# A change to a kernel

A Trainium2 kernel in raw Bass. Each change is traced through the code before it is run; then its result is given, and at the end why.

## The inputs

From the reference program:

~~~python
D_MODEL = 1024
BATCH = 1
SEQ = 1024
DEPTH = 1
N_META = 16
D_RNN = 1280
LRU_BLOCKS = 10
LRU_BLOCK = D_RNN // LRU_BLOCKS
CONV_WIDTH = 4
LRU_C = 8.0
N_HEADS = 8
HEAD_DIM = 128
KV_RANK = 256
IDX_HEADS = 8
IDX_DIM = 64
TOPK_MAX = 256
Q_BLOCK = 128
D_FF = 4 * D_MODEL
DEEPNORM_ALPHA = (2.0 * DEPTH) ** 0.25
DEEPNORM_BETA = (8.0 * DEPTH) ** -0.25
LN_EPS = 1e-5
NEG_INF = -1e30
IN_SPLITS = (D_RNN, D_RNN, N_HEADS * HEAD_DIM, KV_RANK, IDX_HEADS * IDX_DIM, IDX_DIM, IDX_HEADS, D_MODEL, D_MODEL)
D_IN = sum(IN_SPLITS)
kernel_name = "hybrid_rglru_dsa_gated_deepnorm"
_drawn_inputs = setup_inputs
def setup_inputs(seed: int = 0) -> dict:
    key = jax.random.key(seed)
    ks = jax.random.split(key, 32)
    f32 = jnp.float32
    def nrm(k, shape, scale):
        return jax.random.normal(k, shape, f32) * scale
    u = jax.random.uniform(ks[10], (DEPTH, D_RNN), f32, 0.9, 0.999)
    a0 = u ** (1.0 / LRU_C)
    lam = jnp.log(a0) - jnp.log1p(-a0)
    return {
        "x": nrm(ks[0], (BATCH, SEQ, D_MODEL), 1.0),
        "meta_tokens": nrm(ks[1], (N_META, D_MODEL), 1.0),
        "ln_in_g": 1.0 + nrm(ks[2], (D_MODEL,), 0.02),
        "ln_in_b": nrm(ks[3], (D_MODEL,), 0.02),
        "w_in": nrm(ks[4], (DEPTH, D_MODEL, D_IN), D_MODEL ** -0.5),
        "conv_w": nrm(ks[5], (DEPTH, CONV_WIDTH, D_RNN), CONV_WIDTH ** -0.5),
        "conv_b": nrm(ks[6], (DEPTH, D_RNN), 0.02),
        "w_rg_a": nrm(ks[7], (DEPTH, LRU_BLOCKS, LRU_BLOCK, LRU_BLOCK), LRU_BLOCK ** -0.5),
        "b_rg_a": nrm(ks[8], (DEPTH, D_RNN), 0.02),
        "w_rg_x": nrm(ks[9], (DEPTH, LRU_BLOCKS, LRU_BLOCK, LRU_BLOCK), LRU_BLOCK ** -0.5),
        "b_rg_x": nrm(ks[11], (DEPTH, D_RNN), 0.02),
        "lru_lambda": lam,
        "kv_norm_g": 1.0 + nrm(ks[12], (DEPTH, KV_RANK), 0.02),
        "w_uk": nrm(ks[13], (DEPTH, N_HEADS, KV_RANK, HEAD_DIM), KV_RANK ** -0.5),
        "w_uv": nrm(ks[14], (DEPTH, N_HEADS, KV_RANK, HEAD_DIM), KV_RANK ** -0.5),
        "w_branch_a": nrm(ks[15], (DEPTH, D_RNN, D_MODEL), D_RNN ** -0.5),
        "w_branch_b": nrm(ks[16], (DEPTH, N_HEADS * HEAD_DIM, D_MODEL), (N_HEADS * HEAD_DIM) ** -0.5),
        "w_out": nrm(ks[17], (DEPTH, D_MODEL, D_MODEL), D_MODEL ** -0.5 * DEEPNORM_BETA),
        "ln1_g": 1.0 + nrm(ks[18], (DEPTH, D_MODEL), 0.02),
        "ln1_b": nrm(ks[19], (DEPTH, D_MODEL), 0.02),
        "w_up": nrm(ks[20], (DEPTH, D_MODEL, D_FF), D_MODEL ** -0.5),
        "b_up": nrm(ks[21], (DEPTH, D_FF), 0.02),
        "w_down": nrm(ks[22], (DEPTH, D_FF, D_MODEL), D_FF ** -0.5 * DEEPNORM_BETA),
        "b_down": nrm(ks[23], (DEPTH, D_MODEL), 0.02),
        "ln2_g": 1.0 + nrm(ks[24], (DEPTH, D_MODEL), 0.02),
        "ln2_b": nrm(ks[25], (DEPTH, D_MODEL), 0.02),
    }
def setup_inputs(seed=0):
    import zlib
    import numpy as np
    out = dict(_drawn_inputs(seed))
    spreads = {}
    factors = {'meta_tokens': 3.285,
     'conv_b': 2.818,
     'b_rg_a': 200.0,
     'b_rg_x': 64.0,
     'kv_norm_g': 8.0,
     'ln1_g': 2.785,
     'ln1_b': 2.688,
     'b_up': 4.592,
     'b_down': 19.037,
     'ln2_g': 23.186,
     'ln2_b': 22.849,
     'w_rg_a': 3.266}
    for name, (base, spread) in spreads.items():
        noise = np.random.default_rng([zlib.crc32(name.encode()), seed]).standard_normal(out[name].shape)
        drawn = base * np.exp(spread * noise) if base else spread * noise
        out[name] = __import__('jax').numpy.asarray(drawn.astype(out[name].dtype))
    for name, factor in factors.items():
        out[name] = (out[name] * factor).astype(out[name].dtype)
    return out
~~~

## The kernel

This version passes the check below. Parts that the changes do not touch are left out, as marked.

~~~python
from contextlib import ExitStack
import concourse.bass as bass
from concourse import mybir
F32 = mybir.dt.float32
F32R = mybir.dt.float32r
I32 = mybir.dt.int32
BF16 = mybir.dt.bfloat16
ALU = mybir.AluOpType
ACT = mybir.ActivationFunctionType
AX_X = mybir.AxisListType.X
P = 128
D = 1024
KC = D // P
S = 1024
META = 16
T = S + META
NT = S // P
D_RNN = 1280
NB = D_RNN // P
HEADS = 8
RANK = 256
RC = RANK // P
IDX_HEADS = 8
IDX_DIM = 64
N_KW = IDX_DIM + IDX_HEADS
TOPK = 256
# ... lines 27 to 29 left out
NEG = -1e30
ALPHA = 2.0 ** 0.25
SCALE = float(P) ** -0.5
IDX_SCALE = IDX_HEADS ** -0.5 * IDX_DIM ** -0.5
N_PROJ = 2 * NB + 3 * KC
X_LRU, G_LRU, Q_T, GATE_A, GATE_B = 0, NB, 2 * NB, 2 * NB + KC, 2 * NB + 2 * KC
N_KVQ = RC + IDX_HEADS * IDX_DIM // P + 1
PASSES = ((0, 0), (0, 1), (1, 0))
KEYS = [META + P * (i + 1) for i in range(NT)]
# ... lines 39 to 42 left out
MB_OFF = [sum(KEYS[:i]) for i in range(NT)]
MB_LEN = sum(KEYS)
# ... lines 45 to 55 left out
def f32(ap):
    return ap.bitcast(F32)
class Kit:
    spent = []
    def __init__(self, nc, stage):
        self.nc, self.stage, self.ctx = nc, stage, ExitStack()
# ... lines 62 to 66 left out
    def sb(self, name, shape, dt=F32):
        return self.ctx.enter_context(self.nc.sbuf_tensor(f"{self.stage}_{name}", shape, dt))
    def ps(self, name, shape, dt=F32):
        return self.ctx.enter_context(self.nc.psum_tensor(f"{self.stage}_{name}", shape, dt))
    def sem(self, name):
        self.spent.append(self.nc.alloc_semaphore(name=f"{self.stage}_{name}"))
        return self.spent[-1]
    def block(self):
        return self.ctx.enter_context(self.nc.Block())
def recycle(nc):
    nc.clear_and_free_semaphores(Kit.spent)
    nc.all_engine_barrier()
    Kit.spent.clear()
def refine_rsqrt(dve, var, sd, rs, tmp):
    dve.reciprocal(rs, sd)
    dve.drain()
    dve.scalar_tensor_tensor(out=tmp, in0=rs, scalar=rs, in1=var, op0=ALU.mult, op1=ALU.mult)
    dve.drain()
    dve.tensor_scalar(tmp, tmp, -0.5, 1.5, ALU.mult, ALU.add)
# ... lines 86 to 197 stand in the diff
    ps = k.ps("ps", [P, 2, 3, 512])
    w_loaded = [k.sem("w_loaded0"), k.sem("w_loaded1")]
    w_high = k.sem("w_high_ready")
    w_low = k.sem("w_low_ready")
    mm_done = k.sem("mm_done")
    evicted = k.sem("evicted")
    stored = [k.sem("stored0"), k.sem("stored1")]
    block = k.block()
# ... lines 206 to 220 left out
    if store_to is not None:
        @block.gpsimd
        def _(pool):
            with pool.Fori(0, bodies) as j:
                for s in range(2):
                    pool.wait_ge(evicted, 2 * j + (s + 1))
                    pool.dma_start(store_to(2 * j + s), out_of(s, None)).then_inc(stored[s], 16)
            for s in range(2):
                pool.wait_ge(stored[s], 16 * bodies)
    @block.scalar
    def _(act):
        def split_high(j, s, first):
            act.wait_ge(w_loaded[s], 16 * j + 16)
            if not first:
                act.wait_ge(mm_done, 2 * j + (s - 1))
            act.activation(w[0][:, s], raw[:, s], ACT.Copy).then_inc(w_high, 1)
        def evict(t, s, stores_before, func):
            act.wait_ge(mm_done, t + 1)
            if store_to is not None and stores_before is not None:
                act.wait_ge(stored[s], 16 * stores_before)
# ... lines 241 to 268 left out
    def _(dve):
        def split_low(t, s):
            dve.wait_ge(w_high, t + 1)
            dve.tensor_tensor(w[1][:, s], raw[:, s], f32(w[0][:, s]), ALU.subtract).then_inc(w_low, 1)
# ... lines 273 to 281 left out
    def _(pe):
# ... lines 283 to 294 left out
        with pe.Fori(1, bodies) as j:
            tile(2 * j, 0, False)
            tile(2 * j + 1, 1, False)
        if n_tiles % 2:
            tile(n_tiles - 1, 0, False)
def stage_project_kvq(nc, io, hT, kvq):
    with Kit(nc, "pkv") as k:
        stage_project(nc, k, hT, io["w_kvq"], N_KVQ,
                      lambda s, t: kvq[:, bass.ds(t, 1), :].rearrange("p a n -> p (a n)"), None)
def stage_keys(nc, io, kvq, ctok, cT, kT2, widx):
    with Kit(nc, "keys") as k:
        ident = k.sb("ident", [P, P])
        g = k.sb("g", [P, RANK])
        eps = k.sb("eps", [P, 1])
        stats = k.sb("stats", [P, 6])
        mv = k.sb("mv", [P, NT + 1, 2])
        ms = k.sb("ms", [P, NT + 1])
        sq = k.sb("sq", [P, 2, RANK])
        sd = k.sb("sd", [P, NT + 1, 2])
        rs = k.sb("rs", [P, NT + 1, 2])
        tok = k.sb("tok", [P, 2, RANK + P])
        ps_in = k.ps("ps_in", [P, 2, 512])
        ps_out = k.ps("ps_out", [P, 2, 512])
        consts, id0, id_ready, eps_ready = (k.sem(x) for x in ("consts", "id0", "id_ready", "eps_ready"))
        t_in, sq_ready, var_ready, sd_ready, tok_ready, tok_high, tok_low, t_out, out_high, out_low = (
            k.sem(x) for x in ("t_in", "sq_ready", "var_ready", "sd_ready", "tok_ready", "tok_high", "tok_low",
                               "t_out", "out_high", "out_low"))
        block = k.block()
        N = NT + 1
        @block.sync
        def _(sp):
            sp.dma_start(g[:, :], io["kv_norm_g"].partition_broadcast(P)).then_inc(consts, 16)
        @block.gpsimd
        def _(pool):
            pool.memset(ident[:, :], 0.0).then_inc(id0, 1)
            pool.wait_ge(id0, 1)
            pool.affine_select(out=ident[:, :], in_=ident[:, :], compare_op=ALU.not_equal, fill=1.0,
                               base=0, pattern=[[-1, P]], channel_multiplier=1).then_inc(id_ready, 1)
        @block.tensor
        def _(pe):
            pe.wait_ge(id_ready, 1)
# ... lines 336 to 344 left out
            for j in range(N):
# ... lines 346 to 350 left out
                pe.transpose(ps_in[0:n, j % 2, RANK:RANK + N_KW], kvq[0:N_KW, N_KVQ - 1, at:at + n],
                             ident[0:N_KW, 0:N_KW]).then_inc(t_in, 1)
# ... lines 353 to 356 left out
        def _(act):
            act.wait_ge(eps_ready, 1)
            def split_high(j):
                at, n = key_chunk(j)
                act.wait_ge(tok_ready, j + 1)
                act.activation(ctok[0][0:n, j, :], tok[0:n, j % 2, 0:RANK], ACT.Copy).then_inc(tok_high, 1)
                act.wait_ge(t_out, j + 1)
                act.activation(cT[0][:, :, at:at + n], ps_out[:, j % 2, 0:RANK].rearrange(
                    "p (c n) -> p c n", c=RC)[:, :, 0:n], ACT.Copy)
                act.activation(kT2[0][:, at:at + n], ps_out[:, j % 2, RANK:RANK + n], ACT.Copy).then_inc(out_high, 1)
            for j in range(N):
                at, n = key_chunk(j)
                act.wait_ge(t_in, j + 1)
                act.activation(sq[0:n, j % 2, :], ps_in[0:n, j % 2, 0:RANK], ACT.Square, scale=RANK ** -0.5,
                               accum_out=ms[0:n, j:j + 1]).then_inc(sq_ready, 1)
                act.wait_ge(sq_ready, j + 1)
                act.wait_ge(var_ready, j + 1)
                act.activation(sd[0:n, j, 0:1], ms[0:n, j:j + 1], ACT.Sqrt, bias=eps[0:n, :])
                act.activation(sd[0:n, j, 1:2], mv[0:n, j, 1:2], ACT.Sqrt, bias=eps[0:n, :]).then_inc(sd_ready, 1)
                if j >= 1:
                    split_high(j - 1)
            split_high(N - 1)
        @block.vector
        def _(dve):
            dve.memset(eps[:, :], EPS).then_inc(eps_ready, 1)
            dve.wait_ge(consts, 16)
            def split_low(j):
                at, n = key_chunk(j)
                dve.wait_ge(tok_high, j + 1)
                dve.tensor_tensor(ctok[1][0:n, j, :], tok[0:n, j % 2, 0:RANK], f32(ctok[0][0:n, j, :]),
                                  ALU.subtract).then_inc(tok_low, 1)
# ... lines 388 to 390 left out
                dve.tensor_tensor(kT2[1][:, at:at + n], ps_out[:, j % 2, RANK:RANK + n], f32(kT2[0][:, at:at + n]),
                                  ALU.subtract).then_inc(out_low, 1)
            for j in range(N):
# ... lines 394 to 398 left out
                dve.bn_aggr(mv[0:n, j, :], stats[0:n, :]).then_inc(var_ready, 1)
                dve.wait_ge(sd_ready, j + 1)
                dve.reciprocal(rs[0:n, j, :], sd[0:n, j, :])
                if j >= 1:
                    dve.tensor_scalar(widx[0:n, j - 1, :], ps_in[0:n, j % 2, RANK + IDX_DIM:RANK + N_KW], IDX_SCALE,
                                      None, ALU.mult)
                dve.drain()
                dve.scalar_tensor_tensor(out=tok[0:n, j % 2, 0:RANK], in0=ps_in[0:n, j % 2, 0:RANK],
                                         scalar=rs[0:n, j, 0:1], in1=g[0:n, :], op0=ALU.mult, op1=ALU.mult)
                dve.tensor_scalar(tok[0:n, j % 2, RANK:RANK + IDX_DIM], kcols, mv[0:n, j, 0:1], rs[0:n, j, 1:2],
                                  ALU.subtract, ALU.mult)
                dve.tensor_scalar(tok[0:n, j % 2, RANK + IDX_DIM:RANK + P], kcols, mv[0:n, j, 0:1], rs[0:n, j, 1:2],
                                  ALU.subtract, ALU.mult).then_inc(tok_ready, 1)
                if j >= 1:
                    split_low(j - 1)
            split_low(N - 1)
def stage_indexer(nc, kvq, kT2, widx, scores):
    with Kit(nc, "idx") as k:
        qs = k.sb("qs", [P, IDX_HEADS, S], F32R)
        qh = k.sb("qh", [P, S], F32R)
        relu = k.sb("relu", [P, 2, T])
        ps = k.ps("ps", [P, 2, 3, 512])
        q_high, q_low, logits, relu_ready, summed, tri = (
            k.sem(x) for x in ("q_high", "q_low", "logits", "relu_ready", "summed", "tri"))
        stacked = [k.sem(f"stacked{m}") for m in range(IDX_HEADS // 2)]
        block = k.block()
        M = IDX_HEADS // 2
        @block.sync
        def _(sp):
            for m in range(M):
                sp.wait_ge(q_low, m + 1)
                for e in range(2):
                    rows = slice(64 * e, 64 * e + 64)
                    sp.dma_start(f32(qs[0:64, 2 * m + e, :]), f32(qh[rows, :])).then_inc(stacked[m], 16)
                    sp.dma_start(f32(qs[64:P, 2 * m + e, :]), kvq[rows, RC + m, META:T]).then_inc(stacked[m], 16)
        work = [(i, h) for i in range(1, NT) for h in range(IDX_HEADS)]
        @block.scalar
        def _(act):
            for m in range(M):
                if m >= 1:
                    act.wait_ge(stacked[m - 1], 64)
                act.activation(qh[:, :], kvq[:, RC + m, META:T], ACT.Copy).then_inc(q_high, 1)
            for n, (i, h) in enumerate(work):
                act.wait_ge(logits, n + 1)
                if n >= 2:
                    act.wait_ge(summed, n - 1)
                for q, (at, w) in enumerate(pieces(KEYS[i])):
                    last = act.activation(relu[:, n % 2, at:at + w], ps[:, n % 2, q, 0:w], ACT.Relu)
                last.then_inc(relu_ready, 1)
        @block.vector
        def _(dve):
            for m in range(M):
                dve.wait_ge(q_high, m + 1)
                dve.tensor_tensor(kvq[:, RC + m, META:T], kvq[:, RC + m, META:T], f32(qh[:, :]),
                                  ALU.subtract).then_inc(q_low, 1)
            for n, (i, h) in enumerate(work):
                dve.wait_ge(relu_ready, n + 1)
                if n >= 1:
                    dve.wait_ge(summed, n)
                sc = scores[:, SC_OFF[i]:SC_OFF[i] + KEYS[i]]
                if h == 0:
                    dve.tensor_scalar(sc, relu[:, n % 2, 0:KEYS[i]], widx[:, i, 0:1], None,
                                      ALU.mult).then_inc(summed, 1)
                else:
                    dve.scalar_tensor_tensor(out=sc, in0=relu[:, n % 2, 0:KEYS[i]], scalar=widx[:, i, h:h + 1],
                                             in1=sc, op0=ALU.mult, op1=ALU.add).then_inc(summed, 1)
        @block.gpsimd
        def _(pool):
            for i in range(1, NT):
                pool.wait_ge(summed, IDX_HEADS * i)
                at = SC_OFF[i] + KEYS[i] - P
                pool.affine_select(out=scores[:, at:at + P], in_=scores[:, at:at + P], compare_op=ALU.is_ge,
                                   fill=NEG, base=0, pattern=[[-1, P]], channel_multiplier=1).then_inc(tri, 1)
            pool.wait_ge(tri, NT - 1)
        @block.tensor
        def _(pe):
            for n, (i, h) in enumerate(work):
                if i == 1:
                    pe.wait_ge(stacked[h // 2], 64)
                if n >= 2:
                    pe.wait_ge(relu_ready, n - 1)
                for part in range(2):
                    for q, (at, w) in enumerate(pieces(KEYS[i])):
                        last = pe.matmul(ps[:, n % 2, q, 0:w], qs[:, h, P * i:P * i + P],
                                         kT2[part][:, at:at + w], start=(part == 0), stop=(part == 1))
                last.then_inc(logits, 1)
N_SEL = NT - 1
def tile_scores(scores, i):
    return scores[:, SC_OFF[i]:SC_OFF[i] + KEYS[i]]
def select_setup(dve, scores, sel, junk):
    for i in range(1, NT):
        dve.tensor_scalar(tile_scores(junk, i), tile_scores(scores, i), 0.0, 0.0, ALU.is_ge, ALU.add,
                          accum_out=sel["count"][:, i - 1:i])
# ... lines 492 to 499 left out
    dve.tensor_scalar(sel["sign"][:, :], sel["count"][:, :], float(TOPK), None, ALU.is_ge)
    dve.drain()
    dve.tensor_scalar(sel["sign"][:, :], sel["sign"][:, :], 2.0, -1.0, ALU.mult, ALU.add)
    dve.drain()
    for i in range(1, NT):
        dve.tensor_scalar(tile_scores(scores, i), tile_scores(scores, i), sel["sign"][:, i - 1:i], None, ALU.mult)
    dve.drain()
def select_bit(dve, scores, sel, junk):
    dve.tensor_tensor(sel["cand"][:, :], sel["found"][:, :], sel["bit"][:, :], ALU.bitwise_or)
    dve.drain()
    for i in range(1, NT):
        dve.tensor_scalar(tile_scores(junk, i), tile_scores(scores, i), f32(sel["cand"][:, i - 1:i]), 0.0,
                          ALU.is_ge, ALU.add, accum_out=sel["count"][:, i - 1:i])
    dve.tensor_scalar(sel["bit"][:, :], sel["bit"][:, :], 1, None, ALU.logical_shift_right)
    dve.drain()
    dve.tensor_tensor(sel["more"][:, :], sel["count"][:, :], sel["rank"][:, :], ALU.is_ge)
# ... lines 516 to 541 stand in the diff
        stage = k.sb("stage", [P, 2, T])
        work = k.sb("work", [P, 3, T])
        junk = k.sb("junk", [P, SC_LEN], BF16)
        sel = {n: k.sb(n, [P, N_SEL], I32 if n in ("found", "bit", "cand", "neg", "more") else F32)
               for n in ("count", "rank", "rank_neg", "sign", "thr", "left", "found", "bit", "cand", "neg", "more")}
        def vector_work(dve, split_low):
            split_low(0, 0)
            split_low(1, 1)
            select_setup(dve, scores, sel, junk)
            with dve.Fori(1, 17) as j:
# ... lines 552 to 561 stand in the diff
                      vector_work, lambda t: (ACT.Gelu_apprx_tanh if G_LRU <= t < Q_T else
                                              ACT.Sigmoid if t >= GATE_A else ACT.Copy))
    with Kit(nc, "tri") as k:
        done = k.sem("done")
        zero = k.sem("zero")
        block = k.block()
        @block.gpsimd
        def _(pool):
            pool.memset(maskb[:, 0:KEYS[0]], 0.0).then_inc(zero, 1)
            pool.wait_ge(zero, 1)
            for i in range(NT):
                at = MB_OFF[i] + KEYS[i] - P
                pool.affine_select(out=maskb[:, at:at + P], in_=maskb[:, at:at + P], compare_op=ALU.is_ge,
                                   fill=NEG, base=0, pattern=[[-1, P]], channel_multiplier=1).then_inc(done, 1)
            pool.wait_ge(done, NT)
# ... lines 577 to 582 left out
def stage_latent_weights(nc, io, wuk, wuv):
    with Kit(nc, "wuq") as k:
        raw = k.sb("raw", [P, 2, HEADS * RANK])
        loaded, high, low = k.sem("loaded"), k.sem("high"), k.sem("low")
        block = k.block()
        @block.sync
        def _(sp):
            sp.dma_start(raw[:, 0, :], io["w_uk"]).then_inc(loaded, 16)
            sp.dma_start(raw[:, 1, :], io["w_uv"]).then_inc(loaded, 16)
        @block.scalar
        def _(act):
            act.wait_ge(loaded, 32)
            for s, w in enumerate((wuk, wuv)):
                act.activation(w[0][:, :], raw[:, s, :], ACT.Copy).then_inc(high, 1)
        @block.vector
        def _(dve):
            for s, w in enumerate((wuk, wuv)):
                dve.wait_ge(high, s + 1)
                dve.tensor_tensor(w[1][:, :], raw[:, s, :], f32(w[0][:, :]), ALU.subtract).then_inc(low, 1)
            dve.wait_ge(low, 2)
def stage_absorb(nc, io, g, wuk, lat):
    with Kit(nc, f"abs{g}") as k:
        raw = k.sb("raw", [P, 2, GQ])
        q = [k.sb("q_high", [P, 2, GQ], F32R), k.sb("q_low", [P, 2, GQ], F32R)]
        ps = k.ps("ps", [P, 4, 512])
        loaded = [k.sem("loaded0"), k.sem("loaded1")]
        q_high, q_low, done, high, low = (k.sem(x) for x in ("q_high", "q_low", "done", "high", "low"))
        block = k.block()
        at = META + GQ * g
        @block.sync
        def _(sp):
            for h in range(HEADS):
                if h >= 2:
                    sp.wait_ge(q_low, h - 1)
                sp.dma_start(raw[:, h % 2, :], io["projT"][Q_T + h, :, at:at + GQ]).then_inc(loaded[h % 2], 16)
# ... lines 618 to 657 left out
def stage_attend(nc, g, ctok, cT, maskb, lat):
    with Kit(nc, f"att{g}") as k:
        ident = k.sb("ident", [P, P])
# ... lines 661 to 664 left out
        U = len(units)
        top = k.sb("top", [P, U])
        bias = k.sb("bias", [P, U])
# ... lines 668 to 676 left out
        block = k.block()
# ... lines 678 to 693 left out
        def _(pool):
            pool.memset(ident[:, :], 0.0).then_inc(id0, 1)
            pool.wait_ge(id0, 1)
            pool.affine_select(out=ident[:, :], in_=ident[:, :], compare_op=ALU.not_equal, fill=1.0,
                               base=0, pattern=[[-1, P]], channel_multiplier=1).then_inc(id_ready, 1)
# ... lines 699 to 758 left out
        def _(act):
# ... lines 760 to 773 left out
            for u in range(U):
# ... lines 775 to 783 left out
                act.activation(prob[:, u % 2, 0:n], masked[:, u % 2, 0:n], ACT.Exp, bias=bias[:, u:u + 1],
                               scale=SCALE, accum_out=total[:, u:u + 1]).then_inc(exped, 1)
# ... lines 786 to 827 left out
def stage_expand(nc, io, g, wuv, lat):
    with Kit(nc, f"exp{g}") as k:
# ... lines 830 to 832 left out
        stored = [k.sem("stored0"), k.sem("stored1")]
        block = k.block()
# ... lines 835 to 846 left out
        def _(act):
            for h in range(HEADS):
                act.wait_ge(done, h + 1)
                if h >= 2:
                    act.wait_ge(stored[h % 2], 16 * (h // 2))
                act.activation(out[:, h % 2, :], ps[:, h % 2, :], ACT.Copy).then_inc(ready, 1)
        @block.sync
        def _(sp):
            for h in range(HEADS):
                sp.wait_ge(ready, h + 1)
                sp.dma_start(io["oT"][h, :, GQ * g:GQ * g + GQ], out[:, h % 2, :]).then_inc(stored[h % 2], 16)
            for s in range(2):
                sp.wait_ge(stored[s], 16 * (HEADS // 2))
PARAMS = ("conv0", "conv1", "conv2", "conv3", "conv_b", "b_a", "b_x", "lam")
PAD = 3
def stage_recurrent(nc, io):
    with Kit(nc, "lru") as k:
        par = k.sb("par", [P, len(PARAMS), NB])
        rate = k.sb("rate", [P, NB])
        tmp = k.sb("tmp", [P, 6, NB])
# ... lines 867 to 878 left out
        root = k.sb("root", [P, T])
# ... lines 880 to 884 left out
        loaded = [k.sem("loaded0"), k.sem("loaded1")]
        gelu_loaded = [k.sem("gelu_loaded0"), k.sem("gelu_loaded1")]
        stored = [k.sem("stored0"), k.sem("stored1")]
# ... lines 888 to 903 left out
        block = k.block()
# ... lines 905 to 977 left out
        def _(pool):
            def step(n, s, i):
                pool.wait_ge(gate_ready, n + 1)
                if not before(n, 1):
                    pool.wait_ge(input_ready, n)
                pool.tensor_tensor(gated[:, :], gate[:, :], conv[:, s, :], ALU.mult).then_inc(x_gated, 1)
            loop(pool, step)
# ... lines 985 to 1101 left out
            def split_low(b, s):
                dve.wait_ge(high, b + 1)
                dve.tensor_tensor(xs[1][:, s, :], conv[:, s, :], f32(xs[0][:, s, :]), ALU.subtract)
                dve.tensor_tensor(w[1][:, s, :], wraw[:, s, :], f32(w[0][:, s, :]), ALU.subtract).then_inc(low, 1)
# ... lines 1106 to 1140 left out
def stage_branch(nc, io, mixed):
    with Kit(nc, "bra") as k:
# ... lines 1143 to 1152 left out
        x_high, x_low, w_high, w_low, done, ready, high, low = (
            k.sem(n) for n in ("x_high_ready", "x_low_ready", "w_high_ready", "w_low_ready", "done",
                               "ready", "high", "low"))
        block = k.block()
# ... lines 1157 to 1232 left out
def stage_out(nc, io, mixed, acc):
    with Kit(nc, "out") as k:
# ... lines 1235 to 1238 left out
        gain, shift, bd = (k.sb(n, [P, D]) for n in ("gain", "shift", "bd"))
        ident = k.sb("ident", [P, P])
        stats = k.sb("stats", [P, 2, 6])
        mv = k.sb("mv", [P, 2])
        eps, var, sd, rs, tmp = (k.sb(n, [P, 1]) for n in ("eps", "var", "sd", "rs", "tmp"))
# ... lines 1244 to 1251 left out
        block = k.block()
        def psum_of(t):
            return psT[:, t % 2].rearrange("p b (c n) -> p (b c) n", c=4)
        def columns(t):
            return slice(P * t, P * t + P)
# ... lines 1257 to 1269 left out
        def _(pool):
            pool.memset(ident[:, :], 0.0).then_inc(id0, 1)
            pool.wait_ge(id0, 1)
            pool.affine_select(out=ident[:, :], in_=ident[:, :], compare_op=ALU.not_equal, fill=1.0,
                               base=0, pattern=[[-1, P]], channel_multiplier=1).then_inc(id_ready, 1)
        @block.scalar
        def _(act):
            def split_high(t):
                act.wait_ge(transposed, t + 1)
                act.activation(mixed[0][:, :, columns(t)], psum_of(t), ACT.Copy).then_inc(high, 1)
# ... lines 1280 to 1289 left out
        def _(dve):
            def split_low(t):
                dve.wait_ge(high, t + 1)
                dve.tensor_tensor(mixed[1][:, :, columns(t)], psum_of(t), f32(mixed[0][:, :, columns(t)]),
                                  ALU.subtract).then_inc(low, 1)
# ... lines 1295 to 1331 left out
            def transpose(t):
                pe.wait_ge(x1_ready, t + 1)
                if t >= 2:
                    pe.wait_ge(low, t - 1)
                for c in range(KC):
                    last = pe.transpose(psum_of(t)[:, c, :], x1[:, t % 2, P * c:P * c + P], ident[:, :])
                last.then_inc(transposed, 1)
# ... lines 1339 to 1355 left out
FG = 2
NG = NF // FG
def stage_mlp(nc, io, xT, acc):
    with Kit(nc, "mlp") as k:
# ... lines 1360 to 1366 left out
        gain, shift = hid[:, 0, :], hid[:, 1, :]
        stats = k.sb("stats", [P, NT, 2, 6])
        mv = k.sb("mv", [P, NT, 2])
        eps = k.sb("eps", [P, 1])
        var, sd, rs, tmp = (k.sb(n, [P, NT]) for n in ("var", "sd", "rs", "tmp"))
# ... lines 1372 to 1379 left out
        var_ready, sd_ready, normalised, gained, ready, stored = (k.sem(n) for n in (
            "var_ready", "sd_ready", "normalised", "gained", "ready", "stored"))
        block = k.block()
# ... lines 1383 to 1429 left out
        def _(act):
# ... lines 1431 to 1440 left out
            def hidden(g, s, f):
# ... lines 1442 to 1444 left out
                act.activation(hid[:, f, :].rearrange("p (b n) -> p b n", b=2), ps_u[:, f], ACT.Relu,
                               bias=bu[:, bass.ds(FG * g + f, 1)]).then_inc(rectified, 1)
# ... lines 1447 to 1465 left out
        def _(pool):
            pool.wait_ge(ln_loaded, 32)
            for t in range(NT):
                pool.wait_ge(normalised, t + 1)
                pool.tensor_tensor(acc[:, t, :], acc[:, t, :], gain, ALU.mult).then_inc(gained, 1)
        @block.vector
        def _(dve):
# ... lines 1473 to 1487 left out
            def add(g, t):
# ... lines 1489 to 1512 left out
            def statistics(t):
# ... lines 1514 to 1520 left out
            def normalise(t):
                dve.wait_ge(sd_ready, t + 1)
                refine_rsqrt(dve, var[:, t:t + 1], sd[:, t:t + 1], rs[:, t:t + 1], tmp[:, t:t + 1])
                dve.tensor_scalar(acc[:, t, :], acc[:, t, :], mv[:, t, 0:1], rs[:, t:t + 1], ALU.subtract,
                                  ALU.mult).then_inc(normalised, 1)
            def shift_tile(t):
                dve.wait_ge(gained, t + 1)
                dve.tensor_tensor(acc[:, t, :], acc[:, t, :], shift, ALU.add).then_inc(ready, 1)
# ... lines 1529 to 1568 left out
            down_half(NG - 1, 1)
def build_program(nc, io):
    Kit.spent.clear()
    with Kit(nc, "all") as a:
        maskb = a.sb("maskb", [P, MB_LEN], BF16)
        ctok = [a.sb("ctok_high", [P, NT + 1, RANK], F32R), a.sb("ctok_low", [P, NT + 1, RANK], F32R)]
# ... lines 1575 to 1582 stand in the diff
                    kvq = q.sb("kvq", [P, N_KVQ, T])
                    stage_project_kvq(nc, io, hT, kvq)
                    kT2 = [q.sb("kT2_high", [P, T], F32R), q.sb("kT2_low", [P, T], F32R)]
                    widx = q.sb("widx", [P, NT, IDX_HEADS])
                    stage_keys(nc, io, kvq, ctok, cT, kT2, widx)
                    stage_indexer(nc, kvq, kT2, widx, scores)
                stage_project_select(nc, io, hT, scores, maskb)
        recycle(nc)
        with Kit(nc, "atn") as t:
            lat = [t.sb("lat_high", [P, RC * HEADS, GQ], F32R), t.sb("lat_low", [P, RC * HEADS, GQ], F32R)]
            wuk = [t.sb("wuk_high", [P, HEADS * RANK], F32R), t.sb("wuk_low", [P, HEADS * RANK], F32R)]
            wuv = [t.sb("wuv_high", [P, HEADS * RANK], F32R), t.sb("wuv_low", [P, HEADS * RANK], F32R)]
            stage_latent_weights(nc, io, wuk, wuv)
            for g in range(NT // GROUP):
                stage_absorb(nc, io, g, wuk, lat)
# ... lines 1598 to 1609 left out
def layout(inputs):
# ... lines 1611 to 1621 left out
    kvq = tiles(w_in, start[3], RC) + tiles(w_in, start[4], IDX_HEADS * IDX_DIM // P)
# ... lines 1623 to 1645 left out
    arrays, io = {}, {}
    for name, a in layout(inputs).items():
        arrays[f"in_{name}"] = np.ascontiguousarray(a)
        io[name] = nc.dram_tensor(f"in_{name}", a.shape, mybir.dt.from_np(a.dtype), kind="ExternalInput").ap()
    for name, shape in SCRATCH.items():
        io[name] = nc.dram_tensor(f"scratch_{name}", shape, F32, kind="Internal").ap()
# ... lines 1652 to 1655 left out
~~~

## The check

Each version is built for the chip and then run in the instruction-level simulator with its race detector on. The run must end, and the outputs must be finite and agree with the reference within bounds. A version can fail by a data race, a semaphore race, a deadlock, NaN or inf, wrong values, a read of memory that it has not written, or a refusal by the build. The simulator fills memory that was never written with NaN and refuses most reads of bytes that still belong to an earlier tile.

## Change 1, to the kernel above

~~~diff
--- before.py
+++ after.py
@@ -86,112 +86,132 @@
     dve.drain()
     dve.tensor_tensor(rs, rs, tmp, ALU.mult)
     dve.drain()
-def stage_norm(nc, stage, sources, gain, shift, to_dram, hT):
-    with Kit(nc, stage) as k:
-        N = len(sources)
-        rows = [a.shape[0] for a in sources]
+def stage_norm(nc, io, hT):
+    with Kit(nc, "ln0") as k:
+        sources = [io["meta_tokens"]] + [io["x"][P * t:P * t + P, :] for t in range(NT)]
+        N = NT + 1
+        rows = [META] + [P] * NT
         cols = [sum(rows[:t]) for t in range(N)]
-        xin = k.sb("xin", [P, 2, D])
+        xin = k.sb("xin", [P, 3, D])
         hn = k.sb("hn", [P, 2, D])
-        gb = k.sb("gb", [P, 2, D])
+        gain, shift = k.sb("gain", [P, D]), k.sb("shift", [P, D])
         ident = k.sb("ident", [P, P])
         stats = k.sb("stats", [P, 2, 6])
         mv = k.sb("mv", [P, 2])
-        eps = k.sb("eps", [P, 1])
-        var = k.sb("var", [P, 1])
-        sd = k.sb("sd", [P, 1])
-        rs = k.sb("rs", [P, 1])
-        tmp = k.sb("tmp", [P, 1])
+        eps, var, sd, tmp = (k.sb(n, [P, 1]) for n in ("eps", "var", "sd", "tmp"))
+        scale, bias = k.sb("scale", [P, N]), k.sb("bias", [P, N])
         psT = k.ps("psT", [P, 4, 512])
-        (consts, id0, id_ready, var_ready, sd_ready, h_ready, transposed, high, low) = (k.sem(n) for n in (
-            "consts", "id0", "id_ready", "var_ready", "sd_ready", "h_ready", "transposed", "high", "low"))
-        loaded = [k.sem("loaded0"), k.sem("loaded1")]
+        (gain_loaded, shift_loaded, id0, id_ready, var_ready, sd_ready, scale_ready, normed, gained, h_ready,
+         transposed, high, low) = (k.sem(n) for n in (
+             "gain_loaded", "shift_loaded", "id0", "id_ready", "var_ready", "sd_ready", "scale_ready", "normed",
+             "gained", "h_ready", "transposed", "high", "low"))
+        loaded = [k.sem(f"loaded{b}") for b in range(3)]
         stored = [k.sem("stored0"), k.sem("stored1")]
-        stores = [sum(to_dram[i] is not None for i in range(t % 2, t, 2)) for t in range(N + 2)]
         block = k.block()
         def psum_of(t):
             return psT[:, 2 * (t % 2):2 * (t % 2) + 2, :].rearrange("p b (c n) -> p (b c) n", c=4)[:, :, 0:rows[t]]
         def columns(t):
             return slice(cols[t], cols[t] + rows[t])
+        def stores(t, s):
+            return len([i for i in range(1, t + 1) if i % 2 == s])
         @block.sync
         def _(sp):
-            sp.dma_start(gb[:, 0, :], gain.partition_broadcast(P)).then_inc(consts, 16)
-            sp.dma_start(gb[:, 1, :], shift.partition_broadcast(P)).then_inc(consts, 16)
             for t in range(N):
-                if t >= 2:
-                    sp.wait_ge(h_ready, t - 1)
-                sp.dma_start(xin[0:rows[t], t % 2, :], sources[t]).then_inc(loaded[t % 2], 16)
+                if t >= 3:
+                    sp.wait_ge(normed, t - 2)
+                sp.dma_start(xin[0:rows[t], t % 3, :], sources[t]).then_inc(loaded[t % 3], 16)
+                if t == 1:
+                    sp.dma_start(gain[:, :], io["ln_in_g"].partition_broadcast(P)).then_inc(gain_loaded, 16)
+                    sp.dma_start(shift[:, :], io["ln_in_b"].partition_broadcast(P)).then_inc(shift_loaded, 16)
+            for t in range(1, N):
+                sp.wait_ge(h_ready, t + 1)
+                sp.dma_start(io["h_tok"][t - 1], hn[:, t % 2, :]).then_inc(stored[t % 2], 16)
+            for s in range(2):
+                sp.wait_ge(stored[s], 16 * stores(NT, s))
         @block.gpsimd
         def _(pool):
             pool.memset(ident[:, :], 0.0).then_inc(id0, 1)
             pool.wait_ge(id0, 1)
             pool.affine_select(out=ident[:, :], in_=ident[:, :], compare_op=ALU.not_equal, fill=1.0,
                                base=0, pattern=[[-1, P]], channel_multiplier=1).then_inc(id_ready, 1)
+            pool.wait_ge(gain_loaded, 16)
             for t in range(N):
-                if to_dram[t] is not None:
-                    pool.wait_ge(h_ready, t + 1)
-                    pool.dma_start(to_dram[t], hn[0:rows[t], t % 2, :]).then_inc(stored[t % 2], 16)
-            for t in (N, N + 1):
-                pool.wait_ge(stored[t % 2], 16 * stores[t])
+                n, s = rows[t], t % 2
+                pool.wait_ge(normed, t + 1)
+                pool.tensor_tensor(hn[0:n, s, :], hn[0:n, s, :], gain[0:n, :], ALU.mult).then_inc(gained, 1)
         @block.vector
         def _(dve):
-            def split_low(t):
-                dve.wait_ge(high, t + 1)
-                dve.tensor_tensor(hT[1][:, :, columns(t)], psum_of(t), f32(hT[0][:, :, columns(t)]),
-                                  ALU.subtract).then_inc(low, 1)
             dve.memset(eps[:, :], EPS)
             dve.drain()
-            dve.wait_ge(consts, 32)
-            for t in range(N):
-                s, n = t % 2, rows[t]
-                dve.wait_ge(loaded[s], 16 * (t // 2 + 1))
+            def statistics(t):
+                s, n = t % 3, rows[t]
+                dve.wait_ge(loaded[s], 16 * (t // 3 + 1))
                 for c in range(2):
                     dve.bn_stats(stats[0:n, c, :], xin[0:n, s, 512 * c:512 * c + 512])
                 dve.drain()
                 dve.bn_aggr(mv[0:n, :], stats[0:n, :, :])
                 dve.drain()
                 dve.tensor_tensor(var[0:n, :], mv[0:n, 1:2], eps[0:n, :], ALU.add).then_inc(var_ready, 1)
+            def scale_and_bias(t):
+                n, c = rows[t], slice(t, t + 1)
                 dve.wait_ge(sd_ready, t + 1)
-                refine_rsqrt(dve, var[0:n, :], sd[0:n, :], rs[0:n, :], tmp[0:n, :])
-                dve.tensor_scalar(xin[0:n, s, :], xin[0:n, s, :], mv[0:n, 0:1], rs[0:n, 0:1],
-                                  ALU.subtract, ALU.mult)
+                refine_rsqrt(dve, var[0:n, :], sd[0:n, :], scale[0:n, c], tmp[0:n, :])
+                dve.scalar_tensor_tensor(out=bias[0:n, c], in0=mv[0:n, 0:1], scalar=-1.0, in1=scale[0:n, c],
+                                         op0=ALU.mult, op1=ALU.mult).then_inc(scale_ready, 1)
                 dve.drain()
-                if stores[t]:
-                    dve.wait_ge(stored[s], 16 * stores[t])
-                if t >= 2 and hT:
-                    dve.wait_ge(transposed, t - 1)
-                dve.tensor_tensor(hn[0:n, s, :], xin[0:n, s, :], gb[0:n, 0, :], ALU.mult)
-                dve.drain()
-                dve.tensor_tensor(hn[0:n, s, :], hn[0:n, s, :], gb[0:n, 1, :], ALU.add).then_inc(h_ready, 1)
-                if t >= 1 and hT:
-                    split_low(t - 1)
-            if hT:
-                split_low(N - 1)
-        if hT:
-            @block.tensor
-            def _(pe):
-                pe.wait_ge(id_ready, 1)
-                for t in range(N):
-                    pe.wait_ge(h_ready, t + 1)
-                    if t >= 2:
-                        pe.wait_ge(low, t - 1)
-                    n = rows[t]
-                    for c in range(KC):
-                        last = pe.transpose(psum_of(t)[:, c, :], hn[0:n, t % 2, P * c:P * c + P], ident[0:n, 0:n])
-                    last.then_inc(transposed, 1)
+            def shift_tile(t):
+                n, s = rows[t], t % 2
+                dve.wait_ge(gained, t + 1)
+                dve.tensor_tensor(hn[0:n, s, :], hn[0:n, s, :], shift[0:n, :], ALU.add).then_inc(h_ready, 1)
+            def split_low(t):
+                dve.wait_ge(high, t + 1)
+                dve.tensor_tensor(hT[1][:, :, columns(t)], psum_of(t), f32(hT[0][:, :, columns(t)]),
+                                  ALU.subtract).then_inc(low, 1)
+            dve.wait_ge(shift_loaded, 16)
+            for t in range(N + 2):
+                if t < N:
+                    statistics(t)
+                if 1 <= t <= N:
+                    shift_tile(t - 1)
+                if t < N:
+                    scale_and_bias(t)
+                if t >= 2:
+                    split_low(t - 2)
+        @block.tensor
+        def _(pe):
+            pe.wait_ge(id_ready, 1)
+            for t in range(N):
+                pe.wait_ge(h_ready, t + 1)
+                if t >= 2:
+                    pe.wait_ge(low, t - 1)
+                n = rows[t]
+                for c in range(KC):
+                    last = pe.transpose(psum_of(t)[:, c, :], hn[0:n, t % 2, P * c:P * c + P], ident[0:n, 0:n])
+                last.then_inc(transposed, 1)
         @block.scalar
         def _(act):
+            def root(t):
+                n = rows[t]
+                act.wait_ge(var_ready, t + 1)
+                act.activation(sd[0:n, :], var[0:n, :], ACT.Sqrt).then_inc(sd_ready, 1)
+            def normalise(t):
+                n, s = rows[t], t % 2
+                act.wait_ge(scale_ready, t + 1)
+                if t >= 2:
+                    act.wait_ge(transposed, t - 1)
+                    if stores(t - 2, s):
+                        act.wait_ge(stored[s], 16 * stores(t - 2, s))
+                act.activation(hn[0:n, s, :], xin[0:n, t % 3, :], ACT.Identity, bias=bias[0:n, t:t + 1],
+                               scale=scale[0:n, t:t + 1]).then_inc(normed, 1)
             def split_high(t):
                 act.wait_ge(transposed, t + 1)
                 act.activation(hT[0][:, :, columns(t)], psum_of(t), ACT.Copy).then_inc(high, 1)
-            for t in range(N):
-                n = rows[t]
-                act.wait_ge(var_ready, t + 1)
-                act.activation(sd[0:n, :], var[0:n, :], ACT.Sqrt).then_inc(sd_ready, 1)
-                if t >= 1 and hT:
+            for t in range(N + 1):
+                if t < N:
+                    root(t)
+                    normalise(t)
+                if t >= 1:
                     split_high(t - 1)
-            if hT:
-                split_high(N - 1)
 def stage_project(nc, k, hT, weights, n_tiles, out_of, store_to, extra_vector=None, func_of=lambda t: ACT.Copy):
     raw = k.sb("raw", [P, 2, KC, P])
     w = [k.sb("w_high", [P, 2, KC, P], F32R), k.sb("w_low", [P, 2, KC, P], F32R)]
@@ -516,26 +536,25 @@
     dve.drain()
     dve.copy_predicated(sel["found"][:, :], sel["more"][:, :], sel["cand"][:, :])
     dve.drain()
-def select_mask(dve, scores, sel, work, maskb):
-    dve.tensor_tensor(sel["thr"][:, :], f32(sel["found"][:, :]), sel["sign"][:, :], ALU.mult)
-    for i in range(1, NT):
-        n, c = KEYS[i], slice(i - 1, i)
-        above, equal, order = (work[:, q, 0:n] for q in range(3))
-        dve.tensor_scalar(tile_scores(scores, i), tile_scores(scores, i), sel["sign"][:, c], None, ALU.mult)
-        dve.drain()
-        dve.tensor_scalar(above, tile_scores(scores, i), sel["thr"][:, c], 0.0, ALU.is_gt, ALU.add,
-                          accum_out=sel["count"][:, c])
-        dve.tensor_scalar(equal, tile_scores(scores, i), sel["thr"][:, c], None, ALU.is_equal)
-        dve.drain()
-        dve.tensor_tensor_scan(order, equal, equal, 0.0, ALU.add, ALU.max)
-        dve.tensor_scalar(sel["left"][:, c], sel["count"][:, c], -1.0, float(TOPK), ALU.mult, ALU.add)
-        dve.drain()
-        dve.scalar_tensor_tensor(out=equal, in0=order, scalar=sel["left"][:, c], in1=equal, op0=ALU.is_le,
-                                 op1=ALU.mult)
-        dve.drain()
-        dve.tensor_tensor(above, above, equal, ALU.add)
-        dve.drain()
-        dve.tensor_scalar(maskb[:, MB_OFF[i]:MB_OFF[i] + n], above, -1.0, -NEG, ALU.add, ALU.mult)
+def select_mask(dve, i, scores, sel, work, maskb):
+    n, c = KEYS[i], slice(i - 1, i)
+    above, equal, order = (work[:, q, 0:n] for q in range(3))
+    dve.tensor_tensor(sel["thr"][:, c], f32(sel["found"][:, c]), sel["sign"][:, c], ALU.mult)
+    dve.tensor_scalar(tile_scores(scores, i), tile_scores(scores, i), sel["sign"][:, c], None, ALU.mult)
+    dve.drain()
+    dve.tensor_scalar(above, tile_scores(scores, i), sel["thr"][:, c], 0.0, ALU.is_gt, ALU.add,
+                      accum_out=sel["count"][:, c])
+    dve.tensor_scalar(equal, tile_scores(scores, i), sel["thr"][:, c], None, ALU.is_equal)
+    dve.drain()
+    dve.tensor_tensor_scan(order, equal, equal, 0.0, ALU.add, ALU.max)
+    dve.tensor_scalar(sel["left"][:, c], sel["count"][:, c], -1.0, float(TOPK), ALU.mult, ALU.add)
+    dve.drain()
+    dve.scalar_tensor_tensor(out=equal, in0=order, scalar=sel["left"][:, c], in1=equal, op0=ALU.is_le,
+                             op1=ALU.mult)
+    dve.drain()
+    dve.tensor_tensor(above, above, equal, ALU.add)
+    dve.drain()
+    dve.tensor_scalar(maskb[:, MB_OFF[i]:MB_OFF[i] + n], above, -1.0, -NEG, ALU.add, ALU.mult)
     dve.drain()
 def stage_project_select(nc, io, hT, scores, maskb):
     with Kit(nc, "prj") as k:
@@ -552,10 +571,10 @@
                 for s in range(2):
                     split_low(2 * j + s, s)
                     select_bit(dve, scores, sel, junk)
-            select_mask(dve, scores, sel, work, maskb)
-            with dve.Fori(17, N_PROJ // 2) as j:
-                for s in range(2):
-                    split_low(2 * j + s, s)
+            for t in range(34, N_PROJ):
+                split_low(t, t % 2)
+                if t - 33 < NT:
+                    select_mask(dve, t - 33, scores, sel, work, maskb)
         stage_project(nc, k, hT, io["w_rest"], N_PROJ,
                       lambda s, t: stage[:, s, :],
                       lambda t: io["projT"][bass.ds(t, 1)].rearrange("a p n -> (a p) n"),
@@ -1575,8 +1594,7 @@
         cT = [a.sb("cT_high", [P, RC, T], F32R), a.sb("cT_low", [P, RC, T], F32R)]
         with Kit(nc, "hid") as h:
             hT = [h.sb("hT_high", [P, KC, T], F32R), h.sb("hT_low", [P, KC, T], F32R)]
-            stage_norm(nc, "ln0", [io["meta_tokens"]] + [io["x"][P * t:P * t + P, :] for t in range(NT)],
-                       io["ln_in_g"], io["ln_in_b"], [None] + [io["h_tok"][t] for t in range(NT)], hT)
+            stage_norm(nc, io, hT)
             with Kit(nc, "sco") as s:
                 scores = s.sb("scores", [P, SC_LEN])
                 with Kit(nc, "kvq") as q:
~~~

### Trace

1. Hunks in order.
- `stage_norm` setup: it becomes a fixed stage. `xin` goes from 2 to 3 slots, `gb` becomes `gain` and `shift`, and `rs` is replaced by `scale` and `bias` of shape [128, 9]. There are three `loaded` semaphores, new `scale_ready`, `normed` and `gained`, and a new `stores(t, s)`.
- `@block.sync`: it issues the nine loads, the two parameter loads, then the eight stores to `h_tok`, which the Pool queue issued before.
- `@block.gpsimd`: it multiplies `hn` by `gain` in place and issues no stores.
- `@block.vector`: the body is split into `statistics`, `shift_tile`, `scale_and_bias` and `split_low`, skewed over N + 2 trips.
- `@block.tensor`: the same transposes, now unconditional.
- `@block.scalar`: `root`, the new `normalise` writing `hn`, and `split_high`.
- `select_mask`: one tile per call, with `thr` computed per column.
- `vector_work`: mask tiles are interleaved with `split_low` for t = 34 to 43.
- `build_program`: the call changes to match the new signature.

2. Setup and space. Here N = 9, rows are [16, 128, ..., 128], and `cols` is 0, 16, 144 and so on. `xin` grows by 4096 bytes per partition. The outer buffers visible are `maskb` 9472, `ctok` 18432, `cT` 16640 and `hT` 66560 bytes, 111104 together. The stage holds about 29 KiB (`xin` 12288, `hn` 8192, `gain` and `shift` 8192, the rest small). About 140 KB is far from the limit of roughly 208 KiB. `psT` remains four banks, so space raises no objection.

3. New operands. Pool's `tensor_tensor` reads `hn` and `gain`, both in SBUF, so the ban on PSUM for that engine is not touched. `normalise` gives ScalarE a [n, 1] `bias` and `scale` per partition, both forms an ACTIVATE takes. `gain` is written by the DMA that Pool waits for with `pool.wait_ge(gain_loaded, 16)`, and `shift` by the one VectorE waits for with `dve.wait_ge(shift_loaded, 16)`. SP issues both at t == 1, before any of its waits, so neither wait can hang.

4. Vector scratch reuse. Are the single copies of `mv`, `var` and `sd` safe under the skew? `statistics(t)` writes `mv` and drains, then writes `var` with `var_ready`. ScalarE's `root(t)` reads `var` and writes `sd` with `sd_ready`. `scale_and_bias(t)` waits `sd_ready` ≥ t + 1, and `refine_rsqrt` drains after each step. The `bias` instruction then reads `mv`, and a `dve.drain()` follows it. `statistics(t + 1)` comes only after that, so the scratch has no overlap. `scale` was drained before the instruction that increments `scale_ready`, so ScalarE sees both columns.

5. Load slots. Load t waits `normed` ≥ t - 2, which counts tiles 0 to t - 3, and tile t - 3 used slot t % 3. VectorE's read of that slot precedes `scale_ready`, which ScalarE waited for. The semaphore `loaded[t % 3]` has at most one DMA in flight, and the target 16 * (t // 3 + 1) gives 16, 32 and 48 for tiles 0, 3 and 6. The data order holds. What remains is whether these waits can always be met.

6. SP's queue by hand:
- t = 0, 1, 2: loads without a wait, parameters at t = 1.
- t = 3: waits `normed` ≥ 1.
- t = 4: waits `normed` ≥ 2.
- t = 5: waits `normed` ≥ 3.
- t = 6: waits `normed` ≥ 4, so `normalise(3)` must have completed.
- t = 7 and 8: ≥ 5 and ≥ 6.
- Only afterwards does the second loop start: `for t in range(1, N):` with `sp.dma_start(io["h_tok"][t - 1], hn[:, t % 2, :]).then_inc(stored[t % 2], 16)`.

Thus no increment of either `stored` semaphore exists before SP has passed its wait at t = 6.

7. ScalarE by hand, with the question of what `normalise` demands from `stored`.
- t = 0 and t = 1: no `transposed` or `stored` wait. `normed` reaches 2.
- t = 2, s = 0: `transposed` ≥ 1. `stores(0, 0)` ranges over range(1, 1), which is empty, giving 0, so no store wait. `normed` reaches 3.
- t = 3, s = 1: `transposed` ≥ 2. `stores(1, 1)` counts i = 1, giving 1, so the line `act.wait_ge(stored[s], 16 * stores(t - 2, s))` is `stored[1]` ≥ 16.

The only instructions that increment `stored[1]` are SP's stores, and the first of them is tile 1's. Pool's former `dma_start` lines are removed.

8. Are the earlier trips reached? `normalise(2)` needs `transposed` 1, hence `h_ready` 1, hence `shift_tile(0)` in VectorE's trip 1, which needs `gained` 1 from Pool after `normed` 1. All of it is available. For `transposed` 2, `shift_tile(1)` runs in VectorE's trip 2 after `statistics(2)`, also available. ScalarE runs `split_high(0)` and `split_high(1)` in trips 1 and 2. VectorE runs `split_low(0)` in trip 2 and `split_low(1)` in trip 3, after `shift_tile(2)` and `scale_and_bias(3)`. So the program advances to `normalise(3)` and `normed` stops at 3.

9. The cycle. SP passes t = 5 with `normed` = 3 and stops at t = 6 for `normed` ≥ 4. ScalarE stands at `stored[1]` ≥ 16 inside `normalise(3)`, which is the fourth `normed`. SP's stores lie behind its load loop on the same in-order queue. Each waits on the other. VectorE then stops in trip 4 at `shift_tile(3)`, on `gained` ≥ 4, and Pool on `normed` ≥ 4. TensorE finishes tile 2 once `low` reaches 1, then stops on `h_ready` ≥ 4. No other agent increments `stored`, and timing cannot change this. The third `xin` slot only lets SP go ahead to tile 5; nine tiles are needed.

10. Could anything fail before the hang? `hn` slot 0 is rewritten by `normalise(2)` after `transposed` ≥ 1, and tile 0 is not stored. The in-place chain ScalarE, Pool, VectorE is linked by `normed` and `gained`, and the transposes wait `h_ready`. PSUM uses banks 0–1 for even tiles and 2–3 for odd ones. Tile 2's transposes wait `low` ≥ 1, which follows both readers of tile 0. No unordered access appears before the stop.

11. The remaining hunks, briefly. N_PROJ is 44. The loop `Fori(1, 17)` covers tiles 2 to 33, and the new Python loop covers 34 to 43 with slot t % 2, so `split_low` keeps its order and count. `t - 33` gives 1 to 7, every tile with a selection. In `select_mask`, `thr` and the re-signed scores are drained before use, and the final drain protects `work` for the next tile. This part looks sound but comes after the stopped stage. Omitted lines of `stage_project` do not bear on it.

12. Weighing. The cycle between SP's sixth-tile load and ScalarE's fourth normalisation is certain on every schedule and comes in the kernel's first stage. No race, refusal or unwritten read was found ahead of it. The forecast is a deadlock in `ln0`.

Verdict before the run: it deadlocks (chance of passing: 2 in 100).

### Result

The version deadlocked.

~~~text
DeadlockException: Deadlock detected!
simulate(): machine quiescent with 16 timeline(s) still parked — deadlock:
  core 0 I-102: parked on SemWait { wait: SyncWait { sync_type: semaphore, id: 107, ant_name: Some("ln0_normed"), wait_mode: sem_ge_imm, wait_value: Some(4), wait_reg: None }, receive_overhead_ns: 35 }
  core 0 I-208: parked on SemWait { wait: SyncWait { sync_type: semaphore, id: 108, ant_name: Some("ln0_gained"), wait_mode: sem_ge_imm, wait_value: Some(4), wait_reg: None }, receive_overhead_ns: 7 }
  core 0 I-348: parked on SemWait { wait: SyncWait { sync_type: semaphore, id: 109, ant_name: Some("ln0_h_ready"), wait_mode: sem_ge_imm, wait_value: Some(4), wait_reg: None }, receive_overhead_ns: 12 }
  core 0 I-431: parked on SemWait { wait: SyncWait { sync_type: semaphore, id: 117, ant_name: Some("ln0_stored1"), wait_mode: sem_ge_imm, wait_value: Some(16), wait_reg: None }, receive_overhead_ns: 8 }
[cut]
~~~

## Trying a fix

Step 9 found this fault. The printed `ln0_normed` ≥ 4, `ln0_gained` ≥ 4 and `ln0_h_ready` ≥ 4 are its stopped chain, and `ln0_stored1` ≥ 16 is `normalise(3)`. SP has to issue each store between loads, before the load that depends on it.

~~~diff
--- before.py
+++ after.py
@@ -117,14 +117,15 @@
         @block.sync
         def _(sp):
-            for t in range(N):
-                if t >= 3:
+            for t in range(N + 3):
+                if t >= 3 and t < N:
                     sp.wait_ge(normed, t - 2)
-                sp.dma_start(xin[0:rows[t], t % 3, :], sources[t]).then_inc(loaded[t % 3], 16)
+                if t < N:
+                    sp.dma_start(xin[0:rows[t], t % 3, :], sources[t]).then_inc(loaded[t % 3], 16)
                 if t == 1:
                     sp.dma_start(gain[:, :], io["ln_in_g"].partition_broadcast(P)).then_inc(gain_loaded, 16)
                     sp.dma_start(shift[:, :], io["ln_in_b"].partition_broadcast(P)).then_inc(shift_loaded, 16)
-            for t in range(1, N):
-                sp.wait_ge(h_ready, t + 1)
-                sp.dma_start(io["h_tok"][t - 1], hn[:, t % 2, :]).then_inc(stored[t % 2], 16)
+                if t >= 4:
+                    sp.wait_ge(h_ready, t - 2)
+                    sp.dma_start(io["h_tok"][t - 4], hn[:, (t - 3) % 2, :]).then_inc(stored[(t - 3) % 2], 16)
             for s in range(2):
                 sp.wait_ge(stored[s], 16 * stores(NT, s))
~~~

Trip t of SP now issues load t and then the store of tile t - 3. That store waits `h_ready` ≥ t - 2, which needs loads only up to t - 2. Load t needs `normalise(t - 3)`, hence the store of tile t - 5, issued at trip t - 2, so the cycle is gone. Trips 4 to 11 store tiles 1 to 8, four per slot, matching the final waits of 64. The remaining risk is a fault later in the kernel, such as in the mask interleaving, that the hang hid. Chance of passing: 90 in 100.

The patched version passed the check.

The pass confirms that SP's load and store order was the fault; the patched version was not run on a chip. The patch cures it and keeps the stores on SP. Load 5 now also stands behind tile 1's wait for `h_ready` ≥ 2, but that adds no order: its own wait for `normed` ≥ 3 needs `scale_and_bias(2)`, which VectorE runs after `shift_tile(1)`. Pool's queue, which issued the stores before, is another place (not run), if the stores of tiles 1 to 6 stand between its multiplications there, each before the multiplication that depends on it. "SP has to issue each store between loads" is too wide: loads 6 to 8 depend only on the stores of tiles 1 to 3.

## Why change 1 failed

SP works through its queue in order, so a wait placed ahead of an instruction holds that instruction back. A semaphore that only a store increments can therefore not be waited for, directly or through another engine, by a load ahead of that store. Before the change Pool's own queue issued the stores, so no later load's wait stood ahead of them in their queue.

A chip would hang as well (not run): the Trainium skill's DMA page puts a DMA's semaphore wait on the issuing sequencer, and its page on hangs lists unsatisfiable semaphore waits as a cause.

The trace in hindsight. The forecast was right. Steps 6 and 7 decided it, and step 9 closed the cycle. The stops that step 9 predicted for VectorE, Pool and TensorE agree with the message.

One slip: step 12 says "SP's sixth-tile load", but the blocked load is t = 6, the seventh of nine. The cause is untouched.

Step 11 set aside left-out lines of `stage_project` with "do not bear on it", and the failing run never got there. The patched version leaves the new `select_mask` loop as the change wrote it and passes, which bears out "This part looks sound" for the simulator.

To carry over. When stores move onto a queue that also issues loads, run that queue in order and check that no wait in it depends, directly or through other engines (here through the wait for reuse of `hn`), on an instruction queued behind it.
